# Re-ordering of the transpose hops: attention, pooling and cross-attention interleave, with some hops moved to the gpsimd DMA queue

A Trainium2 kernel in Tile, reviewed for correctness before it was run.

## The reference

~~~python
import math
import jax, jax.numpy as jnp
from jax import lax
import numpy as np
D_MODEL = 1024
BATCH = 1
SEQ = 256
DEPTH = 1
MEM_LEN = 256
POOL_WIDTH = D_MODEL // 2
POOL_WINDOWS = (2, 4, 8, 16)
POOL_GROUP = POOL_WIDTH // len(POOL_WINDOWS)
ATTN_WIDTH = D_MODEL - POOL_WIDTH
ATTN_HEAD_DIM = 64
ATTN_HEADS = ATTN_WIDTH // ATTN_HEAD_DIM
IN_WIDTH = POOL_WIDTH + 3 * ATTN_WIDTH
MOBA_BLOCK = 256
MOBA_TOPK = 3
Q_CHUNK = 16
XATTN_HEADS = 4
XATTN_HEAD_DIM = D_MODEL // XATTN_HEADS
D_FF = -(-8 * D_MODEL // (3 * 256)) * 256
DEEPNORM_ALPHA = (2.0 * DEPTH) ** 0.25
DEEPNORM_BETA = (8.0 * DEPTH) ** -0.25
LN_EPS = 1e-5
kernel_name = "hymba_pool_moba_deepnorm_layer"
def layer_norm(x, g, b):
    xf = x.astype(jnp.float32)
    mu = jnp.mean(xf, axis=-1, keepdims=True)
    var = jnp.mean(jnp.square(xf - mu), axis=-1, keepdims=True)
    return ((xf - mu) * lax.rsqrt(var + LN_EPS) * g + b).astype(x.dtype)
def multiscale_pool(u, w_pool, pool_scale):
    B_, S_, _ = u.shape
    uf = u.astype(jnp.float32)
    cs = jnp.pad(jnp.cumsum(uf, axis=1), ((0, 0), (1, 0), (0, 0)))
    t = jnp.arange(S_)
    groups = []
    for g, w in enumerate(POOL_WINDOWS):
        sl = slice(g * POOL_GROUP, (g + 1) * POOL_GROUP)
        c_hi = cs[:, 1:, sl]
        c_lo = jnp.pad(cs[:, :S_ + 1 - w, sl], ((0, 0), (w - 1, 0), (0, 0)))
        count = jnp.minimum(t + 1, w).astype(jnp.float32)[None, :, None]
        groups.append((c_hi - c_lo) / count - uf[..., sl])
    pooled = jnp.stack(groups, axis=2)
    mixed = jnp.einsum('bsgc,gcd->bsgd', pooled, w_pool.astype(jnp.float32))
    return (mixed.reshape(B_, S_, POOL_WIDTH) * pool_scale).astype(u.dtype)
def moba_attention(q, k, v):
    B_, S_, H, Dh = q.shape
    nb = -(-S_ // MOBA_BLOCK)
    s_pad = nb * MOBA_BLOCK
    pad = ((0, 0), (0, s_pad - S_), (0, 0), (0, 0))
    q, k, v = [jnp.pad(a, pad).transpose(0, 2, 1, 3) for a in (q, k, v)]
    kb = k.reshape(B_, H, nb, MOBA_BLOCK, Dh)
    vb = v.reshape(B_, H, nb, MOBA_BLOCK, Dh)
    k_mean = jnp.mean(kb.astype(jnp.float32), axis=3)
    topk = min(MOBA_TOPK, nb - 1)
    scale = ATTN_HEAD_DIM ** -0.5
    n_chunks = -(-S_ // Q_CHUNK)
    gather_blocks = jax.vmap(jax.vmap(lambda tab, ix: tab[ix]))
    def chunk_fn(ci):
        q0 = ci * Q_CHUNK
        blk = q0 // MOBA_BLOCK
        qc = lax.dynamic_slice_in_dim(q, q0, Q_CHUNK, axis=2)
        k_own = lax.dynamic_slice_in_dim(k, blk * MOBA_BLOCK, MOBA_BLOCK, axis=2)
        v_own = lax.dynamic_slice_in_dim(v, blk * MOBA_BLOCK, MOBA_BLOCK, axis=2)
        qpos = q0 + jnp.arange(Q_CHUNK)
        kpos = blk * MOBA_BLOCK + jnp.arange(MOBA_BLOCK)
        s_own = jnp.einsum('bhqd,bhkd->bhqk', qc, k_own,
                           preferred_element_type=jnp.float32) * scale
        s_own = jnp.where(kpos[None, :] <= qpos[:, None], s_own, -jnp.inf)
        if topk > 0:
            gate = jnp.einsum('bhqd,bhnd->bhqn', qc.astype(jnp.float32), k_mean)
            gate = jnp.where(jnp.arange(nb) < blk, gate, -jnp.inf)
            _, idx = lax.top_k(gate, topk)
            valid = idx < blk
            k_sel = gather_blocks(kb, idx)
            v_sel = gather_blocks(vb, idx)
            s_sel = jnp.einsum('bhqd,bhqnkd->bhqnk', qc, k_sel,
                               preferred_element_type=jnp.float32) * scale
            s_sel = jnp.where(valid[..., None], s_sel, -jnp.inf)
            s_sel = s_sel.reshape(B_, H, Q_CHUNK, topk * MOBA_BLOCK)
            p = jax.nn.softmax(jnp.concatenate([s_sel, s_own], axis=-1), axis=-1)
            p_sel = p[..., :topk * MOBA_BLOCK].reshape(B_, H, Q_CHUNK, topk, MOBA_BLOCK)
            p_own = p[..., topk * MOBA_BLOCK:]
            o = (jnp.einsum('bhqnk,bhqnkd->bhqd', p_sel.astype(v.dtype), v_sel,
                            preferred_element_type=jnp.float32)
                 + jnp.einsum('bhqk,bhkd->bhqd', p_own.astype(v.dtype), v_own,
                              preferred_element_type=jnp.float32))
        else:
            p_own = jax.nn.softmax(s_own, axis=-1)
            o = jnp.einsum('bhqk,bhkd->bhqd', p_own.astype(v.dtype), v_own,
                           preferred_element_type=jnp.float32)
        return o.astype(q.dtype)
    out = lax.map(chunk_fn, jnp.arange(n_chunks))
    out = out.transpose(1, 0, 3, 2, 4).reshape(B_, n_chunks * Q_CHUNK, H, Dh)
    return out[:, :S_]
def memory_cross_attention(h, mem, w_xq, w_xkv, w_xo):
    B_, S_, D = h.shape
    M = mem.shape[1]
    q = (h @ w_xq).reshape(B_, S_, XATTN_HEADS, XATTN_HEAD_DIM)
    kv = mem @ w_xkv
    k = kv[..., :D].reshape(B_, M, XATTN_HEADS, XATTN_HEAD_DIM)
    v = kv[..., D:].reshape(B_, M, XATTN_HEADS, XATTN_HEAD_DIM)
    s = jnp.einsum('bshd,bmhd->bhsm', q, k,
                   preferred_element_type=jnp.float32) * (XATTN_HEAD_DIM ** -0.5)
    p = jax.nn.softmax(s, axis=-1)
    o = jnp.einsum('bhsm,bmhd->bshd', p.astype(v.dtype), v).reshape(B_, S_, D)
    return o @ w_xo
def swiglu(h, w_gate, w_up, w_down):
    return (jax.nn.silu(h @ w_gate) * (h @ w_up)) @ w_down
def setup_inputs(seed: int = 0) -> dict:
    key = jax.random.key(seed)
    ks = jax.random.split(key, 20)
    f32 = jnp.float32
    nrm = lambda k, shape, s: jax.random.normal(k, shape, f32) * s
    L, D = DEPTH, D_MODEL
    return {
        "x": nrm(ks[0], (BATCH, SEQ, D), 1.0),
        "mem": nrm(ks[1], (BATCH, MEM_LEN, D), 1.0),
        "w_in": nrm(ks[2], (L, D, IN_WIDTH), D ** -0.5),
        "w_pool": nrm(ks[3], (L, len(POOL_WINDOWS), POOL_GROUP, POOL_GROUP), POOL_GROUP ** -0.5),
        "pool_scale": 1.0 + nrm(ks[4], (L, POOL_WIDTH), 0.02),
        "w_out": nrm(ks[5], (L, D, D), D ** -0.5 * DEEPNORM_BETA),
        "ln1_g": 1.0 + nrm(ks[6], (L, D), 0.02),
        "ln1_b": nrm(ks[7], (L, D), 0.02),
        "w_xq": nrm(ks[8], (L, D, D), D ** -0.5),
        "w_xkv": nrm(ks[9], (L, D, 2 * D), D ** -0.5),
        "w_xo": nrm(ks[10], (L, D, D), D ** -0.5 * DEEPNORM_BETA),
        "ln2_g": 1.0 + nrm(ks[11], (L, D), 0.02),
        "ln2_b": nrm(ks[12], (L, D), 0.02),
        "w_gate": nrm(ks[13], (L, D, D_FF), D ** -0.5),
        "w_up": nrm(ks[14], (L, D, D_FF), D ** -0.5),
        "w_down": nrm(ks[15], (L, D_FF, D), D_FF ** -0.5 * DEEPNORM_BETA),
        "ln3_g": 1.0 + nrm(ks[16], (L, D), 0.02),
        "ln3_b": nrm(ks[17], (L, D), 0.02),
    }
def reference(x, mem, w_in, w_pool, pool_scale, w_out, ln1_g, ln1_b, w_xq, w_xkv, w_xo,
              ln2_g, ln2_b, w_gate, w_up, w_down, ln3_g, ln3_b):
    B_, S_, _ = x.shape
    h = x
    for l in range(DEPTH):
        z = h @ w_in[l]
        u = z[..., :POOL_WIDTH]
        q = z[..., POOL_WIDTH:POOL_WIDTH + ATTN_WIDTH].reshape(B_, S_, ATTN_HEADS, ATTN_HEAD_DIM)
        k = z[..., POOL_WIDTH + ATTN_WIDTH:POOL_WIDTH + 2 * ATTN_WIDTH].reshape(B_, S_, ATTN_HEADS, ATTN_HEAD_DIM)
        v = z[..., POOL_WIDTH + 2 * ATTN_WIDTH:].reshape(B_, S_, ATTN_HEADS, ATTN_HEAD_DIM)
        pool_out = multiscale_pool(u, w_pool[l], pool_scale[l])
        attn_out = moba_attention(q, k, v).reshape(B_, S_, ATTN_WIDTH)
        mix = jnp.concatenate([pool_out, attn_out], axis=-1) @ w_out[l]
        h = layer_norm(DEEPNORM_ALPHA * h + mix, ln1_g[l], ln1_b[l])
        h = layer_norm(DEEPNORM_ALPHA * h + memory_cross_attention(h, mem, w_xq[l], w_xkv[l], w_xo[l]),
                       ln2_g[l], ln2_b[l])
        h = layer_norm(DEEPNORM_ALPHA * h + swiglu(h, w_gate[l], w_up[l], w_down[l]),
                       ln3_g[l], ln3_b[l])
    return h
_drawn_inputs = setup_inputs
def setup_inputs(seed=0):
    import zlib
    import numpy as np
    out = dict(_drawn_inputs(seed))
    spreads = {}
    factors = {'pool_scale': 8.0,
     'ln1_b': 2.761,
     'ln2_g': 2.728,
     'ln2_b': 2.769,
     'ln3_g': 2.861,
     'ln3_b': 2.874}
    for name, (base, spread) in spreads.items():
        noise = np.random.default_rng([zlib.crc32(name.encode()), seed]).standard_normal(out[name].shape)
        drawn = base * np.exp(spread * noise) if base else spread * noise
        out[name] = __import__('jax').numpy.asarray(drawn.astype(out[name].dtype))
    for name, factor in factors.items():
        out[name] = (out[name] * factor).astype(out[name].dtype)
    return out
~~~

## The kernel before

This version passed the check below.

~~~python
from contextlib import ExitStack
import concourse.bass as bass
import concourse.tile as tile
from concourse import mybir
from concourse.masks import make_identity
from concourse._compat import with_exitstack
F32 = mybir.dt.float32
F32R = mybir.dt.float32r
AF = mybir.ActivationFunctionType
OP = mybir.AluOpType
AX = mybir.AxisListType
P = 128
D = 1024
S = 256
T = S // P
KD = D // P
CW = 256
HD = 64
XH = 4
DFF = 2816
FB = DFF // P
NFC = DFF // CW
WINDOWS = (2, 4, 8, 16)
PADW = 16
ALPHA = 2.0 ** 0.25
EPS = 1e-5
NEG = -3.0e38
RAW_BUFS, W_BUFS, AHEAD = 7, 8, 8
A8_BUFS = 9
PR_BUFS = 6
BUSY = 9
def r32(t):
    return t.bitcast(F32)
class Stream:
    def __init__(self, nc, pool):
        self.nc, self.pool = nc, pool
        self.src, self.raws, self.tiles, self.homes = [], [], [], []
        self.loads, self.splits = {}, {}
        self.used, self.held = 0, True
        self.pace, self.asked = 1, 0
        self.cuts = {}
    def add(self, src, parts=2):
        n = src.shape[1] // parts
        first = len(self.src)
        self.src += [src[:, i * n:(i + 1) * n, :] for i in range(parts)]
        return range(first, len(self.src))
    def before(self, number, load):
        self.loads.setdefault(number, []).append(load)
    def before_split(self, number, split):
        self.splits.setdefault(number, []).append(split)
    def fetch(self, upto, queue):
        while len(self.raws) < min(upto, len(self.src)):
            i = len(self.raws)
            for load in self.loads.pop(i, []):
                load()
            src = self.src[i]
            if i < len(self.homes):
                raw = self.homes[i]
            else:
                raw = self.pool.tile(list(src.shape), F32, tag="raw", name=f"w{i}r", bufs=RAW_BUFS)
            for n, s in enumerate(self.parts(i)):
                (queue[n] if isinstance(queue, tuple) else queue).dma_start(raw[:, :, s], src[:, :, s])
            self.raws.append(raw)
    def parts(self, i):
        return self.cuts.get(i, [slice(0, self.src[i].shape[2])])
    def prepare(self, upto, eng=None):
        nc = self.nc
        while len(self.tiles) < min(upto, len(self.src)):
            i = len(self.tiles)
            src = self.src[i]
            for split in self.splits.pop(i, []):
                split()
            self.fetch(i + 1, nc.sync)
            raw = self.raws[i]
            hi = self.pool.tile(list(src.shape), F32R, tag="hi", name=f"w{i}h")
            lo = self.pool.tile(list(src.shape), F32R, tag="lo", name=f"w{i}l")
            for s in self.parts(i):
                nc.scalar.copy(hi[:, :, s], raw[:, :, s])
            (eng or nc.vector).tensor_sub(lo, raw, r32(hi))
            self.tiles.append((hi, lo))
            self.fetch(max(i + 1, len(self.homes)) + RAW_BUFS, nc.sync)
    def get(self, numbers, k):
        n = self.src[numbers[0]].shape[1]
        self.prepare(numbers[k // n] + 1)
        self.asked += 1
        if not self.held and self.asked % self.pace == 0:
            self.prepare(min(self.used + AHEAD, len(self.tiles) + 1))
        hi, lo = self.tiles[numbers[k // n]]
        return hi[:, k % n, :], lo[:, k % n, :]
    def rows(self, numbers):
        return sum(self.src[i].shape[1] for i in numbers)
    def done(self, numbers, k):
        n = self.src[numbers[0]].shape[1]
        if k % n == n - 1:
            self.used += 1
@with_exitstack
def decoder_layer(
    ctx: ExitStack, tc: tile.TileContext, x, x_t, mem_t, w_qkv, w_u, w_pool, pool_scale, w_out,
    ln1_g, ln1_b, w_xq, w_xk, w_xkv, w_xo, ln2_g, ln2_b, w_gu, w_down, ln3_g, ln3_b, out,
):
    nc = tc.nc
    cp = ctx.enter_context(tc.tile_pool(name="const", bufs=1))
    wp = ctx.enter_context(tc.tile_pool(name="weights", bufs=W_BUFS))
    ap = ctx.enter_context(tc.tile_pool(name="acts", bufs=A8_BUFS))
    sp = ctx.enter_context(tc.tile_pool(name="small", bufs=3))
    pa = ctx.enter_context(tc.tile_pool(name="pacc", bufs=4, space=bass.MemoryType.PSUM))
    pb = ctx.enter_context(tc.tile_pool(name="pmisc", bufs=4, space=bass.MemoryType.PSUM))
    hp = ctx.enter_context(tc.tile_pool(name="hop", bufs=3, space=bass.MemoryType.DRAM))
    ctx.enter_context(tc.manual_schedule())
    early = ctx.enter_context(ExitStack())
    ep = early.enter_context(tc.tile_pool(name="early", bufs=1))
    def a8(name, dt=F32):
        return ap.tile([P, KD, S], dt, tag="a8", name=name)
    def bank(name):
        return pb.tile([P, 512], F32, tag="b", name=name)
    def accbank(name):
        return pa.tile([P, 512], F32, tag="acc", name=name)
    ws = Stream(nc, wp)
    def cols(w, c):
        return ws.add(w[c])
    def rows(w, k0, c0, nk=1, width=D):
        return ws.add(w[k0 * P:(k0 + nk) * P, c0:c0 + width].rearrange("(k p) n -> p k n", p=P), 1)
    def block(w, at, shape):
        j, n = shape
        return w[at:at + P * j * n].rearrange("(p j n) -> p j n", p=P, j=j)
    c_qk = []
    for k in range(KD):
        if k < 3:
            first = [ws.add(block(w_qkv, (2 * k + j) * P * 512, (1, 512)), 1)[0] for j in range(2)]
            c_qk.append(range(first[0], first[1] + 1))
        else:
            c_qk.append(ws.add(block(w_qkv, k * P * 1024, (2, 512)), 1))
    c_v = [ws.add(block(w_qkv, (KD + i) * P * 1024, (2, 512)), 1) for i in range(KD // 2)]
    ws.cuts[0] = [slice(0, 128), slice(128, 256), slice(256, 512)]
    c_u = [cols(w_u, c) for c in range(2)]
    c_xk = [cols(w_xk, c) for c in range(4)]
    c_mix = [rows(w_out, k, 0) for k in range(KD)]
    c_xv = [rows(w_xkv, k, D) for k in range(KD)]
    c_xq = [cols(w_xq, c) for c in range(4)]
    c_xo = [rows(w_xo, k, 0) for k in range(KD)]
    c_gu = [ws.add(w_gu[c], 4) for c in range(NFC)]
    c_dn = [rows(w_down, k, 0) for k in range(FB)]
    xt = ap.tile([P, T, D], F32, tag="a8", name="xt")
    xT = (a8("xTh", F32R), a8("xTl", F32R))
    mT = (a8("mTh", F32R), a8("mTl", F32R))
    def load_x():
        nc.sync.dma_start(xt, x.rearrange("(t p) d -> p t d", p=P))
    xr = a8("xr")
    home = [ap.tile([P, 4, 512], F32, tag="a8", name=f"wr{i}") for i in range(2)]
    ws.homes = [home[0][:, n:n + 1, :] for n in range(4)]
    ws.homes += [home[1][:, 0:1, :], home[1][:, 1:2, :], home[1][:, 2:4, :]]
    def load_xt(k, n=2):
        nc.sync.dma_start(xr[:, k:k + n, :], block(x_t, k * P * S, (n, S)))
    def split_xt(k, n=2):
        split(xT[0][:, k:k + n, :], xT[1][:, k:k + n, :], xr[:, k:k + n, :])
    mr = []
    def load_mem():
        mr.append(a8("mr"))
        nc.sync.dma_start(mr[0], mem_t)
    def split_mem(k):
        split(mT[0][:, k:k + 4, :], mT[1][:, k:k + 4, :], mr[0][:, k:k + 4, :])
    wpl = ep.tile([P, 4, P], F32, name="wpl")
    psc = ep.tile([P, 4], F32, name="psc")
    def load_pool():
        nc.sync.dma_start(wpl, w_pool)
        nc.sync.dma_start(psc, pool_scale)
    gb = {}
    def load_norm(tag, i, v):
        def load():
            gb[tag, i] = nmp.tile([P, D], F32, tag=tag, name=f"{tag}{i}")
            nc.sync.dma_start(gb[tag, i], v[None, :].to_broadcast([P, D]))
        return load
    ws.before(c_v[3][0], load_mem)
    ws.before(c_xk[1][0], load_pool)
    ws.before(c_mix[0][0], load_x)
    ws.before(c_xq[2][0], load_norm("g", 2, ln2_g))
    ws.before(c_xo[0][0], load_norm("b", 2, ln2_b))
    ws.before(c_dn[4][0], load_norm("g", 3, ln3_g))
    ws.before(c_dn[6][0], load_norm("b", 3, ln3_b))
    ident = cp.tile([P, P], F32, name="ident")
    make_identity(nc, ident)
    tri = ep.tile([P, S], F32, name="tri")
    nc.gpsimd.memset(tri, 0.0)
    nc.gpsimd.affine_select(
        out=tri[:, P:], in_=tri[:, P:], compare_op=OP.is_ge, fill=NEG, base=0,
        pattern=[[-1, P]], channel_multiplier=1,
    )
    cnt = ep.tile([P, PADW], F32, name="cnt")
    nc.gpsimd.iota(cnt, pattern=[[1, PADW]], base=1, channel_multiplier=0,
                   allow_small_or_imprecise_dtypes=True)
    mhalf = cp.tile([P, 1], F32, name="mhalf")
    nc.gpsimd.memset(mhalf, -0.5)
    upad = ep.tile([P, 4, PADW + S], F32, name="upad")
    nc.gpsimd.memset(upad[:, :, :PADW], 0.0)
    fac = ep.tile([P, 4, PADW], F32, name="fac")
    def three(ps, w, y, start, stop, part=False):
        (wa, wb), (ya, yb) = w, y
        nc.tensor.matmul(ps, wa, ya, start=start, stop=False, skip_group_check=part)
        nc.tensor.matmul(ps, wa, yb, start=False, stop=False, skip_group_check=part)
        nc.tensor.matmul(ps, wb, ya, start=False, stop=stop, skip_group_check=part)
    def pair(hl, *ix):
        return hl[0][ix], hl[1][ix]
    ALL = slice(None)
    def proj_t(pss, numbers, yT):
        for k in range(KD):
            hi, lo = ws.get(numbers, k)
            y_hi, y_lo = pair(yT, ALL, k)
            for f in range(2):
                s = slice(f * P, (f + 1) * P)
                for n, (w, y) in enumerate(((hi, y_hi), (hi, y_lo), (lo, y_hi))):
                    nc.tensor.matmul(pss[f], w[:, s], y, start=k == 0 and f == 0 and n == 0,
                                     stop=k == KD - 1 and n == 2, skip_group_check=True)
                if f == 1:
                    ws.done(numbers, k)
                yield
    def proj_n(pss, numbers, yT, last=True):
        for k in range(KD):
            for t, ps in pss.items():
                three(ps, pair(yT, ALL, k, slice(t * P, (t + 1) * P)), ws.get(numbers, k), k == 0, k == KD - 1)
            if last:
                ws.done(numbers, k)
            yield
    def proj_rows(acc, chunks, get, pieces, first, last, free, again=False):
        last_k = sum(ws.rows(numbers) for numbers in chunks) - 1
        k0 = 0
        for numbers in chunks:
            nk = ws.rows(numbers)
            for t in sorted({piece[0] for piece in pieces}):
                for j in range(nk):
                    k = k0 + j
                    y = pair(get(k), ALL, slice(t * P, (t + 1) * P))
                    hi, lo = ws.get(numbers, j)
                    for piece in pieces:
                        if piece[0] == t:
                            s = slice(*piece[1:])
                            three(acc[piece], y, (hi[:, s], lo[:, s]), first and k == 0, last and k == last_k,
                                  again)
                    if free and t == pieces[-1][0]:
                        ws.done(numbers, j)
                    yield
            k0 += nk
    def run(gen, n=None):
        while n is None or n > 0:
            if next(gen, gen) is gen:
                return False
            n = None if n is None else n - 1
        return True
    def split(h, l, ps):
        nc.scalar.copy(h, ps)
        nc.vector.tensor_sub(l, ps, r32(h))
    def split_scaled(h, l, ps, scale):
        nc.scalar.mul(h, ps, scale)
        nc.vector.scalar_tensor_tensor(l, ps, scale, r32(h), op0=OP.mult, op1=OP.subtract)
    def transpose_tok(dst, tok, t, k0):
        ps = bank("tp")
        for k in range(4):
            nc.tensor.transpose(ps[:, k * P:(k + 1) * P], tok[:, (k0 + k) * P:(k0 + k + 1) * P], ident)
        ts = slice(t * P, (t + 1) * P)
        split(dst[0][:, k0:k0 + 4, ts], dst[1][:, k0:k0 + 4, ts], ps.rearrange("p (k t) -> p k t", k=4))
    def turned(blocks, n, name):
        st = sp.tile([P, 4, n, 32], F32, name=f"{name}s", tag="pair", bufs=3)
        for at, src in blocks:
            m = src.shape[1]
            nc.vector.transpose(st[:, :, at:at + m, :].rearrange("p j m b -> p m j b"),
                                src.rearrange("p m (j b) -> p m j b", b=32))
        via = hp.tile([P, 4, n * 32], F32, name=f"{name}d")
        nc.sync.dma_start(via, st.rearrange("p j m b -> p j (m b)"))
        return via
    def landed(via, n, name, raw=None):
        if raw is None:
            raw = sp.tile([P, 4, n, 32], F32, name=f"{name}r", tag="pair", bufs=3)
        for j in range(4):
            nc.sync.dma_start(raw[32 * j:32 * (j + 1)].rearrange("p i m b -> p i (m b)"),
                              via[:, j, :].rearrange("(i a) r -> a i r", i=4))
        return raw
    qkT = a8("qkT")
    qT, kT = qkT[:, 0:4, :], qkT[:, 4:8, :]
    def keep_busy(n):
        ps = bank("busy")
        spark = nc.const_aps.tensor(0.0, [P, P], F32)
        for _ in range(n):
            nc.tensor.matmul(ps[:, :P], spark, spark, start=True, stop=True)
    qk = [accbank(f"pqk{i}").rearrange("p (f t) -> p f t", f=2) for i in range(4)]
    def keep_qk(i):
        dst = qkT[:, 2 * i:2 * i + 2, :]
        if i == 0:
            nc.scalar.mul(dst, qk[i], HD ** -0.5)
        elif i == 1:
            nc.vector.tensor_scalar(dst, qk[i], HD ** -0.5, None, op0=OP.mult)
        elif i == 2:
            nc.scalar.copy(dst, qk[i])
        else:
            nc.vector.tensor_copy(dst, qk[i])
    def product_qk(k):
        x_hi, x_lo = pair(xT, ALL, k)
        for j in range(2):
            hi, lo = ws.get(c_qk[k], j)
            halves = (2 * j, 2 * j + 1)
            order = [(i, f, hi, y) for i in halves for f in range(2) for y in (x_hi, x_lo)]
            if k == j == 0:
                order = [(i, f, hi, y) for i in halves for y in (x_hi, x_lo) for f in range(2)]
            order += [(i, f, lo, x_hi) for i in halves for f in range(2)]
            for i, f, w, y in order:
                c = 2 * (i % 2) + f
                nc.tensor.matmul(qk[i][:, f, :], w[:, c * P:(c + 1) * P], y,
                                 start=k == 0 and f == 0 and w is hi and y is x_hi,
                                 stop=k == KD - 1 and w is lo, skip_group_check=True)
                if k == KD - 1 and w is lo and f == 1:
                    keep_qk(i)
            ws.done(c_qk[k], j)
    keep_busy(BUSY)
    for k in range(2, KD, 2):
        ws.before_split(c_qk[k][0], lambda k=k: split_xt(k))
    load_xt(0, 1)
    ws.fetch(1, (nc.scalar, nc.scalar, nc.sync))
    ws.fetch(2, nc.sync)
    load_xt(1, 1)
    ws.fetch(4, nc.sync)
    load_xt(2)
    ws.fetch(7, nc.sync)
    load_xt(4)
    ws.fetch(9, nc.sync)
    load_xt(6)
    for g, w in enumerate(WINDOWS):
        nc.vector.tensor_scalar(fac[:, g, :], cnt, float(w), 1.0 / w, op0=OP.min, op1=OP.mult)
    nc.vector.reciprocal(fac, fac)
    nc.vector.tensor_copy(xT[0][:, 0, :], xr[:, 0, :])
    nc.vector.tensor_sub(xT[1][:, 0, :], xr[:, 0, :], r32(xT[0][:, 0, :]))
    ws.prepare(2)
    split_xt(1, 1)
    ws.held = False
    for k in range(KD):
        ws.held = k >= 6
        product_qk(k)
    ws.held = False
    def exps(dst, src, mx, sign=1.0):
        sm = sp.tile([P, 2], F32, name="sm", bufs=6)
        for j in range(2):
            nc.scalar.activation(dst[:, j, :], src[:, j, :], AF.Exp, bias=mx[:, j:j + 1], scale=sign,
                                 accum_out=sm[:, j:j + 1])
        return sm
    def scaled(dst, sm):
        nc.vector.reciprocal(sm, sm)
        for j in range(2):
            nc.vector.tensor_scalar(dst[:, j, :], dst[:, j, :], sm[:, j:j + 1], None, op0=OP.mult)
    def negmax(src):
        mx = sp.tile([P, 2], F32, name="mx", bufs=6)
        nc.vector.tensor_reduce(mx, src, op=OP.max, axis=AX.X, negate=True)
        return mx
    probs = {}
    def scores(hq, t):
        w = (t + 1) * P
        pss = [bank(f"ps{j}").rearrange("p (h s) -> p h s", h=2) for j in range(2)]
        for h in range(2):
            for j in range(2):
                hs = slice(j * HD, (j + 1) * HD)
                hp = 2 * hq + h
                nc.tensor.matmul(pss[j][:, h, :w], qT[hs, hp, t * P:(t + 1) * P], kT[hs, hp, :w],
                                 start=True, stop=True)
        todo = []
        for j in range(2):
            pr = sp.tile([P, 2, S], F32, name="pr", bufs=PR_BUFS)[:, :, :w]
            mx = sp.tile([P, 2], F32, name="mx", bufs=6)
            for h in range(2):
                nc.vector.tensor_tensor_reduce(pr[:, h, :], pss[j][:, h, :w], tri[:, S - w:], -1.0, -NEG,
                                               op0=OP.add, op1=OP.min, accum_out=mx[:, h:h + 1])
            todo.append((pr, exps(pr, pr, mx, -1.0)))
            probs[hq, t, j] = pr
        for pr, sm in todo:
            scaled(pr, sm)
    cT = (a8("cTh", F32R), a8("cTl", F32R))
    pts = {}
    turns, homes = {}, {}
    def probs_out(hp):
        blocks = []
        for j in range(2):
            for t in range(T):
                pr = probs[hp // 2, t, j][:, hp % 2]
                blocks.append((3 * j + t, pr.rearrange("p (m c) -> p m c", c=P)))
        turns[hp] = turned(blocks, 6, "p")
    def probs_in(hp):
        if hp % 2 == 0:
            homes[hp // 2] = ap.tile([P, 2, KD * P], F32, tag="a8", name=f"pt{hp // 2}")
        raw = homes[hp // 2][:, hp % 2, :4 * 6 * 32].rearrange("p (i m b) -> p i m b", i=4, m=6)
        raw = landed(turns[hp], 6, "p", raw).rearrange("p i m b -> p m i b")
        pts[hp] = [(raw[:, 3 * j:3 * j + 2], raw[:, 3 * j + 2]) for j in range(2)]
    vt = sp.tile([P, T, 512], F32, name="vt", tag="pair", bufs=3)
    def attend(hp):
        po = bank("po")
        for j in range(2):
            hs = slice(j * HD, (j + 1) * HD)
            vs = slice((2 * hp + j) * HD, (2 * hp + j + 1) * HD)
            s0, s1 = pts[hp][j]
            out = po[hs, :S].rearrange("p (t i b) -> p t i b", t=T, i=4)
            nc.tensor.matmul(out, vt[:, 0, vs], s0, start=True, stop=False)
            nc.tensor.matmul(out[:, 1], vt[:, 1, vs], s1, start=False, stop=True)
        split(cT[0][:, 4 + hp, :], cT[1][:, 4 + hp, :], po[:, :S])
    sums = {}
    def windows(g):
        w = WINDOWS[g]
        cur, n = upad[:, g, :], 1
        while n < w:
            nxt = ep.tile([P, PADW + S], F32, name="win", bufs=4)
            nc.gpsimd.tensor_add(nxt[:, 2 * n - 1:], cur[:, 2 * n - 1:], cur[:, n - 1:PADW + S - n])
            cur, n = nxt, 2 * n
        nc.gpsimd.tensor_mul(cur[:, PADW:2 * PADW], cur[:, PADW:2 * PADW], fac[:, g, :])
        sums[g] = cur
    def pool_diff(g):
        pl = upad[:, g, PADW:]
        nc.vector.scalar_tensor_tensor(pl, sums[g][:, PADW:], 1.0 / WINDOWS[g], pl, op0=OP.mult, op1=OP.subtract)
    def mix_pool(g):
        pm = bank("pm")
        nc.tensor.matmul(pm[:, :S], wpl[:, g, :], upad[:, g, PADW:], start=True, stop=True)
        nc.scalar.activation(cT[0][:, g, :], pm[:, :S], AF.Copy, bias=0.0, scale=psc[:, g:g + 1])
        nc.vector.scalar_tensor_tensor(cT[1][:, g, :], pm[:, :S], psc[:, g:g + 1],
                                       r32(cT[0][:, g, :]), op0=OP.mult, op1=OP.subtract)
    def do_v():
        pieces = [(t, 0, 512) for t in range(T)]
        acc = {piece: accbank("pv") for piece in pieces}
        yield from proj_rows(acc, c_v, lambda k: (xT[0][:, k], xT[1][:, k]), pieces, True, True, True)
        for piece in pieces:
            nc.scalar.copy(vt[:, piece[0], :], acc[piece])
    def do_u():
        for c in range(2):
            ps = accbank("pu").rearrange("p (f t) -> p f t", f=2)
            yield from proj_t([ps[:, f, :] for f in range(2)], c_u[c], xT)
            nc.scalar.copy(upad[:, 2 * c:2 * c + 2, PADW:], ps)
            for f in range(2):
                windows(2 * c + f)
    xkT = (a8("xkTh", F32R), a8("xkTl", F32R))
    def do_xk():
        for c in range(4):
            ps = accbank("pxk").rearrange("p (f t) -> p f t", f=2)
            yield from proj_t([ps[:, f, :] for f in range(2)], c_xk[c], mT)
            split(xkT[0][:, 2 * c:2 * c + 2, :], xkT[1][:, 2 * c:2 * c + 2, :], ps)
    v, u, xk = do_v(), do_u(), do_xk()
    ws.pace = 3
    run(v, 2)
    scores(0, 0)
    run(v, 4)
    scores(0, 1)
    run(v)
    probs_out(0)
    run(u, 6)
    scores(1, 0)
    probs_in(0)
    probs_out(1)
    run(u, 10)
    scores(1, 1)
    probs_in(1)
    split_mem(0)
    run(u, 8)
    attend(0)
    pool_diff(0)
    pool_diff(1)
    run(u, 4)
    probs_out(2)
    split_mem(4)
    run(u)
    attend(1)
    run(xk, 12)
    probs_in(2)
    probs_out(3)
    mix_pool(0)
    run(xk, 8)
    mix_pool(1)
    pool_diff(2)
    probs_in(3)
    run(xk, 8)
    attend(2)
    mix_pool(2)
    pool_diff(3)
    ws.pace = 2
    run(xk, 10)
    attend(3)
    mix_pool(3)
    run(xk)
    ws.pace = 1
    early.close()
    nmp = ctx.enter_context(tc.tile_pool(name="norm", bufs=1))
    class Norm:
        def __init__(self, i, tok, dst=None):
            self.i, self.tok = i, tok
            self.r = nmp.tile([P, D], F32, name="r", bufs=2)
            self.dst = self.r if dst is None else dst
            self.st = sp.tile([P, 4, 6], F32, name="st")
            self.n = 0
        def add(self, c0, c1, acc):
            self.sum(c0, c1, acc)
            self.measure(c0, c1)
        def sum(self, c0, c1, acc):
            s = slice(c0, c1)
            nc.vector.scalar_tensor_tensor(self.r[:, s], self.tok[:, s], ALPHA, acc, op0=OP.mult, op1=OP.add)
        def measure(self, c0, c1):
            nc.vector.bn_stats(self.st[:, self.n, :], self.r[:, c0:c1])
            self.n += 1
        def stats(self):
            self.mv = sp.tile([P, 2], F32, name="mv")
            nc.vector.bn_aggr(self.mv, self.st[:, :self.n, :])
            self.rs = sp.tile([P, 1], F32, name="rs")
            nc.vector.tensor_scalar(self.rs, self.mv[:, 1:2], EPS, None, op0=OP.add)
            nc.gpsimd.tensor_tensor(self.rs, self.rs, mhalf, op=OP.pow)
        def centre(self, c0, c1, r=None):
            s = slice(c0, c1)
            r = self.r[:, s] if r is None else r
            nc.vector.scalar_tensor_tensor(r, r, self.mv[:, 0:1], gb["g", self.i][:, s],
                                           op0=OP.subtract, op1=OP.mult)
        def scale(self, c0, c1, r=None):
            s = slice(c0, c1)
            r = self.r[:, s] if r is None else r
            nc.vector.scalar_tensor_tensor(self.dst[:, s], r, self.rs, gb["b", self.i][:, s],
                                           op0=OP.mult, op1=OP.add)
        def finish(self):
            self.stats()
            for half in HALVES:
                self.centre(*half)
            for half in HALVES:
                self.scale(*half)
    HALVES = ((0, 512), (512, D))
    PIECES = tuple((t, *half) for t in range(T) for half in HALVES)
    def project(chunks, get, held, pieces=PIECES):
        acc = {piece: accbank("acc") for piece in PIECES}
        if pieces != PIECES:
            (*_, (_, _, c), _), last = pieces, PIECES[-1]
            acc[pieces[-2]], acc[pieces[-1]] = acc[last][:, :c - last[1]], bank("acc")[:, :last[2] - c]
        head, rest = chunks[:-held], chunks[-held:]
        done = sum(ws.rows(numbers) for numbers in head)
        if head:
            yield from proj_rows(acc, head, get, PIECES, True, pieces != PIECES, True)
        ws.prepare(ws.used + AHEAD)
        ws.prepare(ws.used + W_BUFS, nc.gpsimd)
        ws.held = True
        for piece in pieces:
            yield from proj_rows(acc, rest, lambda k: get(done + k), [piece], not head or piece[1] % 512 != 0, True,
                                 piece == pieces[-1], bool(head) and pieces != PIECES)
            yield piece, acc[last] if pieces != PIECES and piece == pieces[-2] else acc[piece]
    def until(gen):
        for got in gen:
            if got is not None:
                return got
    load_norm("g", 1, ln1_g)()
    load_norm("b", 1, ln1_b)()
    h1 = ap.tile([P, T, D], F32, tag="a8", name="h1")
    mix = project(c_mix, lambda k: (cT[0][:, k], cT[1][:, k]), 4)
    for t in range(T):
        norm = Norm(1, xt[:, t, :], h1[:, t, :])
        for half in HALVES:
            norm.add(*half, until(mix)[1])
        norm.finish()
    run(mix)
    ws.held = False
    h1T = (a8("h1Th", F32R), a8("h1Tl", F32R))
    xv = [ap.tile([P, T, D], F32R, tag="a8", name=f"xv{i}") for i in range(2)]
    def do_xv():
        acc = {piece: accbank("xv") for piece in PIECES}
        yield from proj_rows(acc, c_xv, lambda k: (mT[0][:, k], mT[1][:, k]),
                             PIECES, True, True, True)
        for t, c0, c1 in PIECES:
            split(xv[0][:, t, c0:c1], xv[1][:, t, c0:c1], acc[t, c0, c1])
    def h1_out(t):
        via[t] = turned([(0, h1[:, t, :].rearrange("p (k b) -> p k b", k=KD))], KD, "h")
    def h1_in(t):
        via[t] = landed(via[t], KD, "h")
    def h1_split(t):
        raw = via[t].rearrange("p i k b -> p k i b")
        for k0 in (0, 4):
            h, l = [h[:, k0:k0 + 4, t * P:(t + 1) * P].rearrange("p k (i b) -> p k i b", i=4) for h in h1T]
            split(h, l, raw[:, k0:k0 + 4])
    via = {}
    gv = do_xv()
    run(gv, 1)
    h1_out(0)
    run(gv, 3)
    h1_in(0)
    run(gv, 2)
    h1_out(1)
    run(gv, 2)
    h1_split(0)
    run(gv, 1)
    h1_in(1)
    run(gv, 3)
    h1_split(1)
    run(gv)
    oT = (a8("oTh", F32R), a8("oTl", F32R))
    xqT, xpr, xpt = {}, {}, {}
    def do_xq(h):
        ps = (bank if h == 0 else accbank)("pxq").rearrange("p (f t) -> p f t", f=2)
        yield from proj_t([ps[:, f, :] for f in range(2)], c_xq[h], h1T)
        xqT[h] = [sp.tile([P, 2, S], F32R, name=f"xq{i}", tag="pr", bufs=PR_BUFS) for i in range(2)]
        split_scaled(*xqT[h], ps, 256 ** -0.5)
    def xscores(h):
        ps = bank("xs").rearrange("p (t s) -> p t s", t=2)
        for t in range(T):
            for kk in range(2):
                three(ps[:, t, :], pair(xqT[h], ALL, kk, slice(t * P, (t + 1) * P)), pair(xkT, ALL, 2 * h + kk),
                      kk == 0, kk == 1)
        pr = sp.tile([P, 2, T, P], F32, name="xpr", tag="pr", bufs=PR_BUFS)
        by_t = pr.rearrange("p s t b -> p t s b")
        scaled(by_t, exps(by_t, ps.rearrange("p t (s b) -> p t s b", s=2), negmax(ps)))
        xpr[h] = pr
    def xprobs_out(h):
        via[h] = turned([(0, xpr[h].rearrange("p s t b -> p (s t) b"))], 4, "x")
    def xprobs_in(h):
        via[h] = landed(via[h], 4, "x")
    def xprobs_split(h):
        raw = via[h].rearrange("p i m b -> p m i b")
        st = sp.tile([P, 2, 2, S], F32R, name="xst", tag="pair", bufs=3)
        xpt[h] = st[:, 0], st[:, 1]
        split(*[x.rearrange("p s (t i b) -> p (s t) i b", t=T, i=4) for x in xpt[h]], raw)
    def xprobs_pe(h):
        pp = bank("xpt").rearrange("p (s t) -> p s t", s=2)
        for s in range(2):
            for t in range(T):
                nc.tensor.transpose(pp[:, s, t * P:(t + 1) * P], xpr[h][:, s, t, :], ident)
        st = sp.tile([P, 2, 2, S], F32R, name="xst", tag="pair", bufs=3)
        xpt[h] = st[:, 0], st[:, 1]
        split(*xpt[h], pp)
    def xattend(h):
        po = bank("xo").rearrange("p (d t) -> p d t", d=2)
        for dd in range(2):
            for s in range(2):
                c = h * 256 + dd * P
                three(po[:, dd, :], pair(xv, ALL, s, slice(c, c + P)), pair(xpt[h], ALL, s), s == 0, s == 1)
        split(oT[0][:, 2 * h:2 * h + 2, :], oT[1][:, 2 * h:2 * h + 2, :], po)
    xq = [do_xq(h) for h in range(XH)]
    run(xq[0])
    run(xq[1], 5)
    xscores(0)
    run(xq[1])
    xprobs_out(0)
    run(xq[2], 5)
    xscores(1)
    run(xq[2], 3)
    xprobs_in(0)
    run(xq[2])
    xprobs_out(1)
    run(xq[3], 5)
    xprobs_split(0)
    xscores(2)
    xprobs_in(1)
    run(xq[3], 1)
    xattend(0)
    run(xq[3])
    h2 = ap.tile([P, T, D], F32, tag="a8", name="h2")
    xo = project(c_xo, lambda k: (oT[0][:, k], oT[1][:, k]), 4)
    xprobs_split(1)
    xprobs_pe(2)
    run(xo, 3)
    xscores(3)
    xattend(1)
    xattend(2)
    run(xo, 3)
    xprobs_pe(3)
    run(xo, 2)
    xattend(3)
    h2T = (a8("h2Th", F32R), a8("h2Tl", F32R))
    gT = [(a8(f"gTh{i}", F32R), a8(f"gTl{i}", F32R)) for i in range(3)]
    norm = Norm(2, h1[:, 0, :], h2[:, 0, :])
    for half in HALVES:
        norm.add(*half, until(xo)[1])
    norm.finish()
    norm = Norm(2, h1[:, 1, :], h2[:, 1, :])
    acc0 = until(xo)[1]
    warm = sp.tile([P, 1], F32, name="warm", bufs=1)
    nc.scalar.activation(warm, mhalf, AF.Silu, bias=0.0, scale=1.0)
    run(xo, 3)
    norm.add(*HALVES[0], acc0)
    transpose_tok(h2T, h2[:, 0, :], 0, 0)
    acc1 = until(xo)[1]
    transpose_tok(h2T, h2[:, 0, :], 0, 4)
    norm.add(*HALVES[1], acc1)
    norm.finish()
    run(xo)
    def gated(c, t, ps):
        sg = sgs[c][:, t, :]
        nc.scalar.activation(sg, ps[:, :CW], AF.Silu, bias=0.0, scale=1.0)
        nc.vector.tensor_mul(sg, sg, ps[:, CW:])
    def gated_t(c):
        pt = bank("pgt").rearrange("p (f t) -> p f t", f=2)
        for t in range(T):
            for f in range(2):
                nc.tensor.transpose(pt[:, f, t * P:(t + 1) * P], sgs[c][:, t, f * P:(f + 1) * P], ident)
        i, f = divmod(2 * c, KD)
        split(gT[i][0][:, f:f + 2, :], gT[i][1][:, f:f + 2, :], pt)
    sgs = [sp.tile([P, T, CW], F32, name="sg", tag="pr", bufs=PR_BUFS)]
    first = [accbank("pg") for t in range(T)]
    gu0 = proj_n({0: first[0]}, c_gu[0], h2T, False)
    run(gu0, 7)
    transpose_tok(h2T, h2[:, 1, :], 1, 0)
    run(gu0)
    gated(0, 0, first[0])
    transpose_tok(h2T, h2[:, 1, :], 1, 4)
    ws.held = False
    run(proj_n({1: first[1]}, c_gu[0], h2T))
    gated(0, 1, first[1])
    for c in range(1, NFC):
        sgs.append(sp.tile([P, T, CW], F32, name="sg", tag="pr", bufs=PR_BUFS))
        pss = {t: accbank("pg") for t in range(T)}
        gu = proj_n(pss, c_gu[c], h2T)
        run(gu, 3)
        if c % 2 == 0:
            gated_t(c - 2)
            gated_t(c - 1)
        run(gu)
        for t in range(T):
            gated(c, t, pss[t])
    def store(t, y, c0, c1, queue=nc.sync):
        queue.dma_start(out[t * P:(t + 1) * P, c0:c1], y[:, c0:c1])
    pieces = PIECES[:3] + ((1, 512, 768), (1, 768, D))
    dn = project(c_dn, lambda k: (gT[k // KD][0][:, k % KD], gT[k // KD][1][:, k % KD]), 6, pieces)
    run(dn, 4)
    gated_t(NFC - 1)
    def finish(norm, t, at=None):
        norm.stats()
        norm.centre(0, 512, at)
        norm.centre(512, D)
        norm.scale(0, 512, at)
        store(t, norm.r, 0, 512)
        norm.scale(512, 768)
        store(t, norm.r, 512, 768, nc.scalar)
        norm.scale(768, D)
        store(t, norm.r, 768, D)
    norm = Norm(3, h2[:, 0, :])
    for half in HALVES:
        acc = until(dn)[1]
        for c in (0, 256):
            norm.add(half[0] + c, half[0] + c + 256, acc[:, c:c + 256])
    finish(norm, 0)
    def in_bank(norm, acc, c0, c1):
        nc.vector.scalar_tensor_tensor(acc, norm.tok[:, c0:c1], ALPHA, acc, op0=OP.mult, op1=OP.add)
        nc.vector.bn_stats(norm.st[:, norm.n, :], acc)
        norm.n += 1
    norm = Norm(3, h2[:, 1, :])
    left = until(dn)[1]
    for c in (0, 256):
        in_bank(norm, left[:, c:c + 256], c, c + 256)
    right = until(dn)[1]
    norm.sum(768, D, right[:, 256:])
    norm.add(512, 768, right[:, :256])
    last = until(dn)[1]
    nc.vector.tensor_add(norm.r[:, 768:], norm.r[:, 768:], last)
    norm.measure(768, D)
    finish(norm, 1, left)
    run(dn)
_INS = ["x", "x_t", "mem_t", "w_qkv", "w_u", "w_pool", "pool_scale", "w_out", "ln1_g", "ln1_b", "w_xq", "w_xk",
        "w_xkv", "w_xo", "ln2_g", "ln2_b", "w_gu", "w_down", "ln3_g", "ln3_b"]
def kernel(**inputs):
    import numpy as np
    import concourse.bacc as bacc
    from concourse.bass_utils import run_bass_kernel_spmd
    nc = bacc.Bacc("TRN2", target_bir_lowering=False, num_devices=1)
    arrays, args = {}, []
    given = {name: np.asarray(a).reshape(np.shape(a)[1:]) for name, a in inputs.items()}
    def transposed(a):
        return a.reshape(S, KD, P).transpose(2, 1, 0)
    def chunks(w):
        return w.reshape(KD, P, -1, CW).transpose(2, 1, 0, 3)
    given["w_pool"] = given["w_pool"].transpose(1, 0, 2)
    given["pool_scale"] = given["pool_scale"].reshape(4, P).T
    def blocks(a, groups):
        a = a.reshape(-1, P, a.shape[1])
        return np.concatenate([a[g].transpose(1, 0, 2).ravel() for g in groups])
    w_in, pairs = given["w_in"], [[k, k + 1] for k in range(0, KD, 2)]
    given["x_t"] = blocks(given["x"].T, [[0], [1]] + pairs[1:])
    given["mem_t"] = transposed(given["mem"])
    first = w_in[:3 * P, 512:1536].reshape(3, P, 2, 512).transpose(0, 2, 1, 3)
    given["w_qkv"] = np.concatenate([first.ravel(), w_in[3 * P:, 512:1536].ravel(), blocks(w_in[:, 1536:], pairs)])
    given["w_u"], given["w_xk"] = chunks(given["w_in"][:, :512]), chunks(given["w_xkv"][:, :D])
    given["w_xq"] = chunks(given["w_xq"])
    given["w_gu"] = np.concatenate([chunks(given["w_gate"]), chunks(given["w_up"])], axis=3)
    for name in _INS:
        a = np.ascontiguousarray(given[name])
        arrays[f"in_{name}"] = a
        args.append(nc.dram_tensor(f"in_{name}", a.shape, mybir.dt.from_np(a.dtype), kind="ExternalInput").ap())
    args.append(nc.dram_tensor("out_0", (S, D), F32, kind="ExternalOutput").ap())
    with tile.TileContext(nc) as tc:
        decoder_layer(tc, *args)
    r = run_bass_kernel_spmd(nc, [arrays], core_ids=[0])
    return r.results[0]["out_0"].reshape(1, S, D)
~~~

## The change

The change gives the DRAM round trips that transpose the probabilities and `h1` more time to land, by issuing the `h1` out-hops earlier and the `attend` calls later among the projection matmuls. The `h1` and cross-attention hops move from the sync queue to gpsimd, so that they do not queue behind the weight stream. `h1_out` and `h1_in(0)` now run inside the first norm loop, and `h1_in(1)` right after it. The third cross-attention head uses the DRAM hop in place of the PE transpose.

~~~diff
--- before.py
+++ after.py
@@ -256,22 +256,22 @@
         for k in range(4):
             nc.tensor.transpose(ps[:, k * P:(k + 1) * P], tok[:, (k0 + k) * P:(k0 + k + 1) * P], ident)
         ts = slice(t * P, (t + 1) * P)
         split(dst[0][:, k0:k0 + 4, ts], dst[1][:, k0:k0 + 4, ts], ps.rearrange("p (k t) -> p k t", k=4))
-    def turned(blocks, n, name):
+    def turned(blocks, n, name, queue=nc.sync):
         st = sp.tile([P, 4, n, 32], F32, name=f"{name}s", tag="pair", bufs=3)
         for at, src in blocks:
             m = src.shape[1]
             nc.vector.transpose(st[:, :, at:at + m, :].rearrange("p j m b -> p m j b"),
                                 src.rearrange("p m (j b) -> p m j b", b=32))
         via = hp.tile([P, 4, n * 32], F32, name=f"{name}d")
-        nc.sync.dma_start(via, st.rearrange("p j m b -> p j (m b)"))
+        queue.dma_start(via, st.rearrange("p j m b -> p j (m b)"))
         return via
-    def landed(via, n, name, raw=None):
+    def landed(via, n, name, raw=None, queue=nc.sync):
         if raw is None:
             raw = sp.tile([P, 4, n, 32], F32, name=f"{name}r", tag="pair", bufs=3)
         for j in range(4):
-            nc.sync.dma_start(raw[32 * j:32 * (j + 1)].rearrange("p i m b -> p i (m b)"),
+            queue.dma_start(raw[32 * j:32 * (j + 1)].rearrange("p i m b -> p i (m b)"),
                               via[:, j, :].rearrange("(i a) r -> a i r", i=4))
         return raw
     qkT = a8("qkT")
     qT, kT = qkT[:, 0:4, :], qkT[:, 4:8, :]
@@ -439,42 +439,47 @@
     scores(0, 0)
     run(v, 4)
     scores(0, 1)
     run(v)
+    run(u, 6)
+    scores(1, 0)
     probs_out(0)
     run(u, 6)
-    scores(1, 0)
-    probs_in(0)
+    scores(1, 1)
     probs_out(1)
-    run(u, 10)
-    scores(1, 1)
-    probs_in(1)
     split_mem(0)
     run(u, 8)
-    attend(0)
+    probs_in(0)
+    run(u, 4)
+    split_mem(4)
     pool_diff(0)
     pool_diff(1)
     run(u, 4)
+    probs_in(1)
+    run(u)
+    run(xk, 4)
     probs_out(2)
-    split_mem(4)
-    run(u)
+    run(xk, 8)
+    mix_pool(0)
+    probs_out(3)
+    attend(0)
+    run(xk, 4)
     attend(1)
-    run(xk, 12)
-    probs_in(2)
-    probs_out(3)
-    mix_pool(0)
-    run(xk, 8)
+    run(xk, 4)
     mix_pool(1)
     pool_diff(2)
+    probs_in(2)
+    run(xk, 4)
     probs_in(3)
-    run(xk, 8)
-    attend(2)
+    run(xk, 6)
     mix_pool(2)
     pool_diff(3)
     ws.pace = 2
-    run(xk, 10)
+    run(xk, 8)
+    attend(2)
+    mix_pool(3)
+    run(xk, 8)
     attend(3)
-    mix_pool(3)
     run(xk)
     ws.pace = 1
     early.close()
     nmp = ctx.enter_context(tc.tile_pool(name="norm", bufs=1))
@@ -540,14 +545,23 @@
                 return got
     load_norm("g", 1, ln1_g)()
     load_norm("b", 1, ln1_b)()
     h1 = ap.tile([P, T, D], F32, tag="a8", name="h1")
+    via = {}
+    def h1_out(t):
+        via[t] = turned([(0, h1[:, t, :].rearrange("p (k b) -> p k b", k=KD))], KD, "h", nc.gpsimd)
+    def h1_in(t):
+        via[t] = landed(via[t], KD, "h", queue=nc.gpsimd)
     mix = project(c_mix, lambda k: (cT[0][:, k], cT[1][:, k]), 4)
     for t in range(T):
         norm = Norm(1, xt[:, t, :], h1[:, t, :])
         for half in HALVES:
             norm.add(*half, until(mix)[1])
         norm.finish()
+        h1_out(t)
+        if t == 1:
+            h1_in(0)
+    h1_in(1)
     run(mix)
     ws.held = False
     h1T = (a8("h1Th", F32R), a8("h1Tl", F32R))
     xv = [ap.tile([P, T, D], F32R, tag="a8", name=f"xv{i}") for i in range(2)]
@@ -556,30 +570,17 @@
         yield from proj_rows(acc, c_xv, lambda k: (mT[0][:, k], mT[1][:, k]),
                              PIECES, True, True, True)
         for t, c0, c1 in PIECES:
             split(xv[0][:, t, c0:c1], xv[1][:, t, c0:c1], acc[t, c0, c1])
-    def h1_out(t):
-        via[t] = turned([(0, h1[:, t, :].rearrange("p (k b) -> p k b", k=KD))], KD, "h")
-    def h1_in(t):
-        via[t] = landed(via[t], KD, "h")
     def h1_split(t):
         raw = via[t].rearrange("p i k b -> p k i b")
         for k0 in (0, 4):
             h, l = [h[:, k0:k0 + 4, t * P:(t + 1) * P].rearrange("p k (i b) -> p k i b", i=4) for h in h1T]
             split(h, l, raw[:, k0:k0 + 4])
-    via = {}
     gv = do_xv()
-    run(gv, 1)
-    h1_out(0)
-    run(gv, 3)
-    h1_in(0)
-    run(gv, 2)
-    h1_out(1)
-    run(gv, 2)
+    run(gv, 7)
     h1_split(0)
-    run(gv, 1)
-    h1_in(1)
-    run(gv, 3)
+    run(gv, 5)
     h1_split(1)
     run(gv)
     oT = (a8("oTh", F32R), a8("oTl", F32R))
     xqT, xpr, xpt = {}, {}, {}
@@ -598,11 +599,11 @@
         by_t = pr.rearrange("p s t b -> p t s b")
         scaled(by_t, exps(by_t, ps.rearrange("p t (s b) -> p t s b", s=2), negmax(ps)))
         xpr[h] = pr
     def xprobs_out(h):
-        via[h] = turned([(0, xpr[h].rearrange("p s t b -> p (s t) b"))], 4, "x")
+        via[h] = turned([(0, xpr[h].rearrange("p s t b -> p (s t) b"))], 4, "x", nc.gpsimd)
     def xprobs_in(h):
-        via[h] = landed(via[h], 4, "x")
+        via[h] = landed(via[h], 4, "x", queue=nc.gpsimd)
     def xprobs_split(h):
         raw = via[h].rearrange("p i m b -> p m i b")
         st = sp.tile([P, 2, 2, S], F32R, name="xst", tag="pair", bufs=3)
         xpt[h] = st[:, 0], st[:, 1]
@@ -629,30 +630,30 @@
     run(xq[1])
     xprobs_out(0)
     run(xq[2], 5)
     xscores(1)
-    run(xq[2], 3)
     xprobs_in(0)
     run(xq[2])
     xprobs_out(1)
     run(xq[3], 5)
-    xprobs_split(0)
     xscores(2)
     xprobs_in(1)
-    run(xq[3], 1)
-    xattend(0)
+    xprobs_split(0)
     run(xq[3])
+    xprobs_out(2)
     h2 = ap.tile([P, T, D], F32, tag="a8", name="h2")
     xo = project(c_xo, lambda k: (oT[0][:, k], oT[1][:, k]), 4)
+    xattend(0)
     xprobs_split(1)
-    xprobs_pe(2)
-    run(xo, 3)
     xscores(3)
+    xprobs_in(2)
+    run(xo, 4)
     xattend(1)
-    xattend(2)
-    run(xo, 3)
+    run(xo, 2)
+    xprobs_split(2)
     xprobs_pe(3)
     run(xo, 2)
+    xattend(2)
     xattend(3)
     h2T = (a8("h2Th", F32R), a8("h2Tl", F32R))
     gT = [(a8(f"gTh{i}", F32R), a8(f"gTl{i}", F32R)) for i in range(3)]
     norm = Norm(2, h1[:, 0, :], h2[:, 0, :])
~~~

## The check

The check is the build for the chip, then a run in the instruction-level simulator with its race detector on. The run must end, and the outputs must be finite and agree with the reference within bounds. The ways it can end:

A. it passes
B. a data race: two accesses to the same memory (SBUF, PSUM or DRAM) that nothing orders, a PSUM bank conflict among them
C. a semaphore race: a wait that different increments can meet, or an increment or clear that is not ordered with a wait and can change what the wait sees
D. deadlock or hang: instructions wait on each other for ever, whether the build finds the cycle, the simulator stops, or the run times out
E. NaN or inf turns up in an output or on the way
F. wrong values: finite, but they differ from the reference by more than the check allows
G. a read of memory that was never written or still holds another tile's data, or an access out of bounds
H. the build refuses the kernel: no space, an operand or instruction that the hardware rules do not allow, or a check of the builder such as low-precision accumulation
I. the chip stops the program with an error

## The review, before the run

The arithmetic is untouched; program order and DMA queues move, and the third cross-attention head's transpose goes through a DRAM hop. The main risk is therefore slot lifetime under `tc.manual_schedule()`, where each engine is taken to run its instructions as the code lists them.

**Tag `pr`, 6 slots (`PR_BUFS = 6`): least trusted.**
- Each `scores(hq, t)` call takes two tiles, one per `j`. Their first write is the vector instruction `nc.vector.tensor_tensor_reduce(pr[:, h, :], ...)`.
- A tile for `hq = 0` is read by both `probs_out(0)` and `probs_out(1)`, through `probs[hp // 2, t, j][:, hp % 2]`. It is free only after the vector transposes of `probs_out(1)`.
- Old order: `scores(0,0)`, `scores(0,1)`, `probs_out(0)`, `scores(1,0)`, `probs_out(1)`, `scores(1,1)`. Live tiles run 2, 4, 4, 6, then 2 after `probs_out(1)`, then 4. The peak is exactly 6.
- New order: `scores(0,0)`, `scores(0,1)`, `scores(1,0)`, `probs_out(0)`, `scores(1,1)`, `probs_out(1)`. Live tiles run 2, 4, 6, 6, then 8 wanted.
- `probs_out(0)` frees nothing, because half `[:, 1]` of all four `hq = 0` tiles is still to be read. The two `hq = 1` tiles wait for `probs_out(2)` and `probs_out(3)`.
- The seventh tile's first write, on vector in `scores(1,1)`, therefore waits for a release by transposes that stand later on the same vector queue. No other engine can free a slot, so the wait is circular.
- Only a scheduler that moved `probs_out(1)` ahead of the blocked reduce would escape. The hand interleave and `manual_schedule` argue against that.

**Tag `pair`, 3 slots.**
- Self-attention: `vt` holds one until `attend(3)`. The `turned` tiles share two and are freed by their own DMA. `probs_in` lands in an `a8` tile.
- `h1`: `st0`, `st1` and `raw0` fill three; `raw1` takes `st0`'s slot once its DMA has ended.
- Cross-attention: at `xprobs_out(2)`, `raw1`, `xst0` and `st2` are live. `xattend(0)` precedes `xprobs_split(1)`, and `xattend(1)` precedes `xprobs_split(2)`. Safe.

**Tag `pr` in later phases.** Each query projection takes two and each `xpr` one; the reads come soon enough. Safe.

**DRAM hop, 3 slots.** In the order out0, out1, in0, in1, out2, out3, in2, in3 at most two hop tiles are still to be read at a time. Write and read are ordered by tile dependencies, and each hop keeps its out and in on one queue. The Trainium skill's DMA page says queue order alone does not order a dependent DMA, but Tile adds the completion wait.

**Tag `a8`, 9 slots.** `split_mem(0)` now precedes `probs_in(0)`; the live set is two `xT`, `mr`, `xt`, two `mT` and `pt0`, which is 7. Later two `mT`, two `cT`, two `xkT`, `pt0`, `pt1` and `xt` make 9, after `xT`, `qkT` and `mr` are done. Safe.

**Tag `win`, 4 slots.** `windows(0)` and `windows(1)` run within the first 20 steps of `u`. `pool_diff(0)` and `pool_diff(1)` come at 24, before `windows(2)`. Safe.

**Generator counts.** `u` runs 6+6+8+4+4 = 28 of 32, then the rest. `xk` runs 46 of 64, then the rest. `xo` runs 4+2+2 = 8 head steps: k = 0, 1 need `xattend(0)` and k = 2, 3 need `xattend(1)`, both already issued. `split_mem(4)` precedes `xk`. Safe.

**Reads before writes.** Every `attend` follows its `probs_in`, every `mix_pool` its `pool_diff`, and every `h1_split` its `h1_in`. `load_pool` is fetched before `mix_pool(0)`.

**PSUM.** Banks and start flags are unchanged; `scores` takes two of four banks and its reduces free them. Safe.

**Gpsimd queue.** These are plain fp32 DMAs, which that queue allows. They wait on vector work or earlier DMAs, and the loads also on the release of a `pair` slot.

**Numerics.** Head 2 goes through an exact fp32 transpose either way.

Chances: A 11%, B 2%, C 1%, D 80%, E 1%, F 1%, G 2%, H 2%, I 0%.

Forecast: D.

## The result

The version deadlocked.

~~~text
DeadlockException: Deadlock detected!
Tile pr_665 (needed by I-667, InstCustomDveAnt from kernel.py::365) is waiting for a slot of tag 'pr' (without tag= or offset=, a tile's tag is its name) of pool 'small' (bufs=6); all of that tag's slots are held by pr_462, pr_469, pr_506, pr_513, pr_607, pr_614.
If the tiles on a line above must be live at the same time, raise bufs= for their tag or give some of them another tag.
  line 777, in kernel: with tile.TileContext(nc) as tc:
~~~

## The repair

A later version passed the same check. Against the failing version:

~~~diff
--- before.py
+++ after.py
@@ -444,8 +444,8 @@
     scores(1, 0)
     probs_out(0)
     run(u, 6)
+    probs_out(1)
     scores(1, 1)
-    probs_out(1)
     split_mem(0)
     run(u, 8)
     probs_in(0)
~~~

## Why

**The fault.** It lies in the new order of five calls: `scores(0, 0)`, `scores(0, 1)`, `scores(1, 0)`, `probs_out(0)`, `scores(1, 1)`, with `probs_out(1)` only after them.

Each `scores` call makes two tiles with `sp.tile([P, 2, S], F32, name="pr", bufs=PR_BUFS)`, one per `j`, and `PR_BUFS` is 6. Each tile holds two heads in its second dimension.

`probs_out(hp)` reads `probs[hp // 2, t, j][:, hp % 2]`. The four tiles of `hq = 0` are therefore read half by `probs_out(0)` and half by `probs_out(1)`. None can be released before the transposes of `probs_out(1)`.

**The count, in code order.**
1. `scores(0, 0)` takes two slots, `scores(0, 1)` two more, and `scores(1, 0)` the last two. All six are held.
2. `probs_out(0)` reads one half of the four `hq = 0` tiles and releases none of them.
3. `scores(1, 1)` needs a seventh tile, at its first write, `nc.vector.tensor_tensor_reduce(pr[:, h, :], ...)`.
4. `probs_out(1)`, which would release four tiles, comes after that. The two `hq = 1` tiles wait for `probs_out(2)` and `probs_out(3)`, later still.

The holders' last reads thus stand after the waiter. The seventh tile waits for a slot, and the slots wait for vector transposes that follow the blocked vector instruction under `tc.manual_schedule()`. The build reports the cycle.

The message agrees. Only `scores` gives a tile the name `pr`; the other users of the tag are named `xq…`, `xpr` and `sg`. The six holders, `pr_462` to `pr_614`, are the two tiles each of `scores(0, 0)`, `scores(0, 1)` and `scores(1, 0)`. The waiter `pr_665` is the seventh, the first tile of `scores(1, 1)`.

The version before did not meet this. It ran `probs_out(0)`, `scores(1, 0)`, `probs_out(1)`, `scores(1, 1)`. The count peaked at exactly 6, fell to 2 and rose to 4.

**The repair.** It moves the one call `probs_out(1)` ahead of `scores(1, 1)`. All four `hq = 0` tiles then have their last read before the seventh tile is asked for. Two tiles remain live, and `scores(1, 1)` makes four. This cures the fault, because it removes the cycle rather than hiding it.

The repair's two changed lines are that one move, and nothing else differs. The move of `scores(1, 0)` ahead of `probs_out(0)` stays in the passing version, so it alone is not at fault; `probs_out(0)` frees no slot, so its place before or after `scores(1, 0)` does not change the count. The later `probs_in` and `attend` calls, the gpsimd queue for the `h1` and cross-attention hops, `h1_out` in the norm loop and the third cross-attention head's hop also stay, and have nothing to do with the failure.

**Not settled.** Raising `PR_BUFS` to 8 would meet this count, since at most eight `pr` tiles would be live here. It costs two slots of 2 KiB per partition; whether that fits is not run. The runs do not show how much time the new order saves.

## On a chip

The build stops with the deadlock, so no program reaches a chip. Had such a wait been emitted, the vector engine would hang: the Trainium skill's TensorE page ("TensorE: Matmul & The Clock Gate") describes VectorE's queue as strict FIFO, and its page "Debugging Trainium Hangs" names unsatisfiable dependencies as one cause of hangs. No chip run is shown.

## The review in hindsight

The review was right, in letter and in cause. The deciding step was to look at what one `probs_out` call actually releases: "`probs_out(0)` frees nothing, because half `[:, 1]` of all four `hq = 0` tiles is still to be read."

A count that paired each `probs_out` with some freed slots would have found room. Reading the index `probs[hp // 2, t, j][:, hp % 2]` shows that two calls share each tile.

It compared the old order's count, "Live tiles run 2, 4, 4, 6, then 2 after `probs_out(1)`", with the new order's "8 wanted". It also named the waiter, the seventh tile in `scores(1,1)`, which the message's six holders and `pr_665` bear out. It went on to check that the release sat later on the same vector queue, which turns a wait into a cycle.

The chance left for a pass rested on a scheduler that might move `probs_out(1)` forward. The build shows that it did not.

## What to carry to other kernels

When calls are re-ordered in a hand-scheduled kernel, recount the live tiles of every tag at each first write, with the last read of each tile placed in the new order. A tile packed with data for two consumers is released only after the second one, so the first consumer must be counted as freeing nothing. If the count exceeds `bufs` and every read that would free a slot stands later on the engine that waits, a schedule that keeps code order deadlocks, as the build reported here. Where a tag's old peak equals `bufs` exactly, check that a slot is still released between that peak and the tag's next first write.
